# A change to a kernel

A Trainium2 kernel in raw Bass. Each change is traced through the code before it is run; then its result is given, and at the end why.

## The inputs

From the reference program:

~~~python
D_MODEL = 1024
BATCH = 1
SEQ = 128
DEPTH = 4
DEC_BATCH = 1
DEC_SEQ = 256
PAST_LEN = 128
GRID_W = 64
N_MIXERS = 4
Q_BLOCK = 128
RMS_EPS = 1e-6
ROPE_THETA = 10000.0
NEG_INF = -1e30
D_FF = 2816
FFN_RES = 0.5
N_MOD = 9
HEAD_DIM = 64
A_HEADS = 16
A_KV_HEADS = 4
A_WINDOW = 128
B_HEADS = 16
B_KV_HEADS = 4
C_HEADS = 16
C_Q_RANK = 384
C_KV_RANK = 256
C_NOPE = 64
C_ROPE = 32
C_V = 64
C_QK = C_NOPE + C_ROPE
D_HEADS = 16
NA_ROWS = 8
NA_COLS = 16
NA_QCOLS = 16
NA_KCOLS = 2 * NA_COLS
N_A = (DEPTH + 3) // 4
N_B = (DEPTH + 2) // 4
N_C = (DEPTH + 1) // 4
N_D = DEPTH // 4
kernel_name = 'hybrid_diffusion_interleaved_step'
~~~

The reference program's inputs, by name, type and shape:

~~~text
x_prompt: float32 [1, 128, 1024]
x_sample: float32 [1, 256, 1024]
cache_a_k: float32 [1, 1, 128, 4, 64]
cache_a_v: float32 [1, 1, 128, 4, 64]
cache_b_k: float32 [1, 1, 128, 4, 64]
cache_b_v: float32 [1, 1, 128, 4, 64]
cache_c_kv: float32 [1, 1, 128, 256]
cache_c_krope: float32 [1, 1, 128, 32]
cache_d_k: float32 [1, 1, 128, 16, 64]
cache_d_v: float32 [1, 1, 128, 16, 64]
c: float32 [1, 1024]
c_ctx: float32 [1024]
mod_w: float32 [4, 1024, 9216]
mod_b: float32 [4, 9216]
norm_ff1: float32 [4, 1024]
norm_mix: float32 [4, 1024]
norm_ff2: float32 [4, 1024]
ff1_w_gu: float32 [4, 1024, 5632]
ff1_w_down: float32 [4, 2816, 1024]
ff2_w_gu: float32 [4, 1024, 5632]
ff2_w_down: float32 [4, 2816, 1024]
a_w_qkv: float32 [1, 1024, 1536]
a_q_norm: float32 [1, 64]
a_k_norm: float32 [1, 64]
a_sink: float32 [1, 16]
a_w_o: float32 [1, 1024, 1024]
b_w_qkv: float32 [1, 1024, 1536]
b_q_norm: float32 [1, 64]
b_k_norm: float32 [1, 64]
b_w_o: float32 [1, 1024, 1024]
c_w_down: float32 [1, 1024, 672]
c_q_lnorm: float32 [1, 384]
c_kv_lnorm: float32 [1, 256]
c_w_uq: float32 [1, 384, 1536]
c_w_ukv: float32 [1, 256, 2048]
c_q_norm: float32 [1, 96]
c_k_norm: float32 [1, 96]
c_w_o: float32 [1, 1024, 1024]
d_w_qkv: float32 [1, 1024, 3072]
d_q_norm: float32 [1, 64]
d_k_norm: float32 [1, 64]
d_rpb: float32 [1, 16, 15, 31]
d_w_o: float32 [1, 1024, 1024]
~~~

## The kernel

This version passes the check below. Parts that the changes do not touch are left out, as marked.

~~~python
from contextlib import ExitStack
import numpy as np
import concourse.bass as bass
from concourse import mybir
ALU = mybir.AluOpType
ACT = mybir.ActivationFunctionType
AX = mybir.AxisListType
F32 = mybir.dt.float32
F32R = mybir.dt.float32r
P = 128
D = 1024
KD = D // P
N_CTX = 128
N_LAT = 256
N_TOK = N_CTX + N_LAT
TT = N_TOK // P
N_MOVE = N_TOK + 2
N_PAST = 128
D_FF = 2816
KF = D_FF // P
DEPTH = 4
N_STAGE = 3 * DEPTH
HD = 64
HEADS = 16
KV_HEADS = 4
GRID_W = 64
GRID_H = N_LAT // GRID_W
A_WINDOW = 128
C_Q_RANK, C_KV_RANK, C_ROPE, C_NOPE = 384, 256, 32, 64
KQ, KC = C_Q_RANK // P, C_KV_RANK // P
C_QK = C_NOPE + C_ROPE
C_DOWN = C_Q_RANK + C_KV_RANK + C_ROPE
NA_ROWS, NA_COLS = 8, 16
RPB_R, RPB_C = 2 * NA_ROWS - 1, 2 * NA_COLS - 1
RPB_PAD = GRID_W - NA_COLS
RPB_W = RPB_C + 2 * RPB_PAD
RMS_EPS = 1e-6
# ... lines 38 to 43 left out
DN_CHUNK = KF * P
WO_STEPS = KD // 2
# ... lines 46 to 53 stand in the diff
SLOT = QKV_CHUNK
N_PART = 9
SLAB_SLOTS = 3
BOOT_PARTS = 2
# ... lines 58 to 62 left out
LATE_SLABS = 3
B_NORM = 7
B_DN = (4, 5)
B_S = (0, 2)
B_PT = (4, 5)
# ... lines 68 to 72 left out
GROUPS = {"A": 4, "B": 4, "C": 8, "D": 8}
HPG = {"A": 4, "B": 4, "C": 2, "D": 2}
KVPG = {"A": 1, "B": 1, "C": 2, "D": 2}
def stage_kind(s):
    return "ABCD"[(s // 3) % 4] if s % 3 == 1 else "F"
# ... lines 78 to 85 left out
CB = chunk_base()
def slab_plan():
    plan, n, rows = {}, BOOT_PARTS * KD + LATE_SLABS, KD * N_PART * DEPTH
# ... lines 89 to 102 left out
def proj_tiles(kind):
    return 4 if kind == "C" else TT
def proj_bank(g, t):
    return (t, B_P - t, B_P)[min(g, 2)]
# ... lines 107 to 135 left out
class Count:
    def __init__(self, sem, start=0):
        self.sem, self.n, self.at = sem, start, {}
    def mark(self, key, times=1):
        self.at[key] = self.n
        self.n += times
    def after(self, key, i=0):
        return self.at[key] + i + 1
class Chain:
    def __init__(self, eng, s):
        self.eng, self.sem, self.base, self.per, self.i, self.local = eng, s, 0, 0, None, 0
# ... lines 147 to 149 left out
    def link(self, ins):
        ins.then_inc(self.sem, 1)
        self.local += 1
        self.eng.wait_ge(self.sem, self.value())
# ... lines 154 to 159 left out
    if kind in "AB":
# ... lines 161 to 164 left out
def build(nc, a, out):
    with ExitStack() as ctx:
        def sb(name, shape, dt=F32):
            return ctx.enter_context(nc.sbuf_tensor(name, shape, dt))[:]
        def sem(name):
            return ctx.enter_context(nc.semaphore(name))
        ps = ctx.enter_context(nc.psum_tensor("ps", [P, 8, 512], F32))[:]
        x = sb("x", [P, KD, N_TOK])
        h_hi = sb("h_hi", [P, KD, N_MOVE], F32R)
        h_lo = sb("h_lo", [P, KD, N_MOVE], F32R)
        w_raw = [sb(f"w_raw{i}", [P, SLOT]) for i in range(2)]
        w_hi = [sb(f"w_hi{i}", [P, SLOT], F32R) for i in range(2)]
        w_lo = [sb(f"w_lo{i}", [P, SLOT], F32R) for i in range(2)]
        ident = sb("ident", [P, P])
# ... lines 179 to 198 left out
        w_split_hi = Count(sem("w_split_hi"))
        w_split_lo = Count(sem("w_split_lo"), 2)
        w_used = Count(sem("w_used"), 2)
# ... lines 202 to 210 left out
        x_updated = Count(sem("x_updated"), 2)
# ... lines 212 to 226 left out
        h_ready = Count(sem("h_ready"))
        proj_made = Count(sem("proj_made"))
        raw_ready = Count(sem("raw_ready"))
        rsq_ready = Count(sem("rsq_ready"))
        hms_ready = Count(sem("hms_ready"))
        hrs_ready = Count(sem("hrs_ready"))
# ... lines 233 to 242 left out
        o_made = Count(sem("o_made"))
        ot_hi_ready = Count(sem("ot_hi_ready"))
# ... lines 245 to 250 stand in the diff
        c_hi_ready = sem("c_hi_ready")
        c_t_ready = sem("c_t_ready")
        bias_in = [sem("bias_in0"), sem("bias_in1")]
        out_done = sem("out_done")
        kv_out = sem("kv_out")
        pe_step, act_step, dve_step, pool_step = (sem(n) for n in ("pe_step", "act_step", "dve_step", "pool_step"))
# ... lines 257 to 259 left out
        for s in range(N_STAGE):
# ... lines 261 to 265 left out
            if kind == "F":
                for c in (act_ready, a_ready, u_ready, silu_ready, act_hi_ready, prod_ready):
                    c.mark(s, GU_STEPS)
                rbc_ready.mark(s)
# ... lines 270 to 278 stand in the diff
                    rsq_ready.mark((s, g))
                    hms_ready.mark((s, g))
                    hrs_ready.mark((s, g))
# ... lines 282 to 306 left out
        tiles = {}
        for kind in "FABCD":
            with ExitStack() as own:
# ... lines 310 to 328 left out
                if kind == "C":
# ... lines 330 to 334 left out
                    cdn = v["cdn"].rearrange("p t c -> p (t c)")
                    v["sqq"] = cdn[:, 0:6 * C_QK].rearrange("p (t h c) -> p t h c", t=TT, h=2)
                    v["sqk"] = cdn[:, 6 * C_QK:6 * C_QK + 8 * C_NOPE].rearrange("p (t h c) -> p t h c", t=4, h=2)
                    early = v["p"][2].rearrange("p h c -> p (h c)")
# ... lines 339 to 344 stand in the diff
                    v["cqT_lo"] = part("cqT_lo", [P, KQ, N_TOK], F32R)
                    v["ckT_hi"] = part("ckT_hi", [P, KC, N_TOK + N_PAST], F32R)
                    v["ckT_lo"] = part("ckT_lo", [P, KC, N_TOK + N_PAST], F32R)
# ... lines 348 to 395 left out
        slab, junk = tiles["F"]["slab"], tiles["F"]["junk"]
# ... lines 397 to 405 left out
        for kind in "ABCD":
# ... lines 407 to 410 left out
        n_down = {"A": 0, "B": 0, "C": 2, "D": 0}
# ... lines 412 to 418 left out
        def width(s, c):
            if c == CB[s + 1] - CB[s]:
                return width(s + 1, 0) if s + 1 < N_STAGE else 0
            if stage_kind(s) == "F":
                return GU_CHUNK if c < GU_STEPS else DN_CHUNK
            return chunk_src(s, c)[1]
# ... lines 425 to 430 left out
        def _(sp):
# ... lines 432 to 455 left out
            for s in range(N_STAGE):
                f = 2 * (s // 3) + (s % 3 == 2)
                if stage_kind(s) == "F":
                    for c in range(GU_STEPS + DN_STEPS):
# ... lines 460 to 465 left out
                        if c == 1 and s % 3 == 2:
                            sp.wait_ge(x_updated.sem, x_updated.after(s - 1, KD - 1))
                            sp.wait_ge(kv_out, kv_sent[s])
# ... lines 469 to 475 left out
                else:
                    for c in range(CB[s + 1] - CB[s]):
                        src, n = chunk_src(s, c)
                        load_w(CB[s] + c - c % 2, c % 2, n, src)
                        if c == 0:
# ... lines 481 to 489 stand in the diff
            pool.memset(neghalf[:], -0.5).then_inc(pool_step, 1)
            pool.wait_ge(pool_step, 2)
            def power(dst, src, ready, key, done):
                pool.wait_ge(ready.sem, ready.after(key))
                n = src.shape[1]
                pool.tensor_tensor(dst, src, neghalf[:, 0:n], ALU.pow).then_inc(done.sem, 1)
            for s in range(N_STAGE):
# ... lines 497 to 501 left out
                pool.wait_ge(w_used.sem, w_used.at[s])
# ... lines 503 to 506 left out
                def load_bias(g):
                    if g >= 2:
                        pool.wait_ge(max_ready.sem, max_ready.after((s, g - 2, 1)))
                    for rl in range(2):
                        for h in range(2):
                            src = a["d_rpb"]
                            at = ((2 * g + h) * RPB_R + 5 - rl) * RPB_W
# ... lines 514 to 516 left out
                                           ).then_inc(bias_in[g % 2], 16)
                if kind == "D":
# ... lines 519 to 534 stand in the diff
                        kw = KVPG[kind] * HD
                        pool.wait_ge(qn_ready.sem, qn_ready.after((s, g)))
                        key = v["kout"][:] if kind == "D" else v["qn"][:, 0, HPG[kind] * HD:HPG[kind] * HD + kw]
                        pool.dma_start(out[f"new_{kind.lower()}_k"][:, g * kw:(g + 1) * kw], key).then_inc(kv_out, 16)
                        pool.dma_start(out[f"new_{kind.lower()}_v"][:, g * kw:(g + 1) * kw],
                                       v["raw"][g % 4][:, 0, QKV_W - kw:QKV_W]).then_inc(kv_out, 16)
            pool.wait_ge(kv_out, kv_sent[N_STAGE - 1])
        @block.tensor
        def _(pe):
            chain = Chain(pe, pe_step)
            pe.sem_inc(w_used.sem, 2)
# ... lines 546 to 589 left out
            def dn_step(s, m, par, first=False):
                c = GU_STEPS + m
                pe.wait_ge(w_split_hi.sem, w_split_hi.after(s, c))
                pe.wait_ge(x_updated.sem, x_updated.at[s] + m - 1)
                if first:
                    pe.wait_ge(act_ready.sem, act_ready.after(s, KF - 3))
                for k in range(KF):
                    if first and k >= KF - 2:
                        pe.wait_ge(act_ready.sem, act_ready.after(s, k))
                    for y in (act_hi, act_lo):
                        pe.matmul(ps[:, B_DN[par], 0:N_TOK], w_hi[par][:, k * P:(k + 1) * P],
                                  y[:, k * N_TOK:(k + 1) * N_TOK], start=(k == 0 and y is act_hi), stop=False)
                pe.wait_ge(w_split_lo.sem, w_split_lo.after(s, c))
                for k in range(KF):
# ... lines 604 to 634 stand in the diff
                if t == 0 and k0 == 0:
                    pe.wait_ge(w_split_hi.sem, w_split_hi.after(s, c))
                    pe.wait_ge(w_split_lo.sem, w_split_lo.after(s, c))
                if g >= 2 and k0 == 0:
                    n = raw_ready.at[(s, g)] + t
                    pe.wait_ge(raw_ready.sem, n)
                project(s, g, t, range(k0, k1))
            def first_projection(s):
                kind = stage_kind(s)
# ... lines 644 to 652 stand in the diff
                kind = stage_kind(s)
                v = tiles[kind]
                g = p // per_pair(kind)
                pe.wait_ge(qn_ready.sem, qn_ready.after((s, g)))
                if p == 0:
                    pe.wait_ge(raw_ready.sem, raw_ready.after((s, 1), proj_tiles(kind) - 1))
                if p >= 2:
                    pe.wait_ge(pt_ready.sem, pt_ready.after((s, p - 2, 1), 1))
                for i, (what, n, w) in enumerate(qkt_types(kind, p)):
                    bank = B_PT[i % 2]
                    if i >= 2:
                        pe.wait_ge(qkt_ready.sem, qkt_ready.after((s, p), i - 2))
                    if kind == "C":
                        col = n + (2 if what == "k" else 0)
# ... lines 667 to 733 left out
                def turned(i, col):
                    return v["pt"][2 * (b % 2) + i][:, col:col + P]
# ... lines 736 to 761 left out
            def compress(s):
                v = tiles["C"]
                for c in range(2):
                    w = C_DOWN_COLS[c]
                    pe.wait_ge(w_split_hi.sem, w_split_hi.after(s, c))
                    pe.wait_ge(w_split_lo.sem, w_split_lo.after(s, c))
                    if c == 0:
                        for k in range(KD):
                            pe.wait_ge(h_ready.sem, h_ready.after(s, k))
                            for t in range(TT):
                                for i, (lh, rh) in enumerate(((h_hi, w_hi), (h_hi, w_lo), (h_lo, w_hi))):
                                    mm = pe.matmul(ps[:, C_BANKS[0][t], 0:w], lh[:, k, t * P:(t + 1) * P],
                                                   rh[0][:, k * w:(k + 1) * w],
                                                   start=(k == 0 and i == 0), stop=(k == KD - 1 and i == 2))
# ... lines 776 to 793 stand in the diff
                for c in range(2):
                    for k in range(KD):
# ... lines 796 to 807 left out
                rows = ident.rearrange("p (n c) -> p n c", n=4)[:, :, 0:2]
# ... lines 809 to 815 left out
            for s in range(N_STAGE):
# ... lines 817 to 835 left out
                            dn_step(s, i + par, par)
                    continue
# ... lines 838 to 846 stand in the diff
                    first, last = ahead(kind, b)
                    if b < BATCHES:
# ... lines 849 to 880 left out
        def _(act):
            chain = Chain(act, act_step)
            def split_hi(n, par, w):
                act.wait_ge(w_landed[par], landed(n))
                act.wait_ge(w_used.sem, n + par + 1)
                act.activation(w_hi[par][:, 0:w], w_raw[par][:, 0:w], ACT.Copy).then_inc(w_split_hi.sem, 1)
# ... lines 887 to 907 left out
            def square(s, m, par):
                act.wait_ge(x_updated.sem, x_updated.after(s, m))
                act.activation(sq[par][:, 0:N_TOK], x[:, m, :], ACT.Square).then_inc(sq_ready.sem, 1)
                if s % 3:
                    if s + 1 < N_STAGE:
                        next_hi(s + 1, m)
# ... lines 914 to 930 left out
            def raw(s, g, t):
# ... lines 932 to 934 left out
                if last:
                    act.wait_ge(w_used.sem, w_used.after(s, n_down[kind] + g))
                else:
                    act.wait_ge(proj_made.sem, proj_made.after((s, g), t))
                if t == 0 and g >= 4 and kind != "C":
                    act.wait_ge(kv_out, kv_sent[s, g - 4])
                bank = ps[:, proj_bank(g, t), :]
                if kind != "C":
# ... lines 943 to 950 stand in the diff
                kind = stage_kind(s)
                v = tiles[kind]
                act.wait_ge(raw_ready.sem, raw_ready.after((s, g), proj_tiles(kind) - 1))
                if kind != "C":
                    if g >= 1:
                        done = hms_ready if kind == "D" else qn_ready
                        act.wait_ge(done.sem, done.after((s, g - 1)))
                    nn = (HPG[kind] + KVPG[kind]) * HD
                    act.activation(v["nrm"][:], v["raw"][g % 4][:, :, 0:nn], ACT.Square).then_inc(rsq_ready.sem, 1)
                    return
                if g == 0:
# ... lines 962 to 968 stand in the diff
                v = tiles[kind]
                for i, (what, n, w) in enumerate(qkt_types(kind, p)):
                    act.wait_ge(qkt_made.sem, qkt_made.after((s, p), i))
                    dst = v["kt" if what == "k" else "qt"][0:w, n, :]
                    src = ps[0:w, B_PT[i % 2], 0:dst.shape[1]]
                    if kind in "AB":
                        act.activation(dst, src, ACT.Copy).then_inc(qkt_ready.sem, 1)
                    else:
                        j = 0 if what == "q" else 1
                        act.activation(dst, src, ACT.Copy, scale=v["gT"][0:w, j:j + 1]).then_inc(qkt_ready.sem, 1)
# ... lines 979 to 989 left out
            def latent_probabilities(s, b):
# ... lines 991 to 999 left out
                if kind == "A":
                    act.wait_ge(sink_shifted.sem, sink_shifted.after((s, p, x)))
                    ins = act.activation(st[:, 3, 0:n], st[:, 3, 0:n], ACT.Exp)
                ins.then_inc(exp_ready.sem, 1)
            def p_copy(s, b):
# ... lines 1005 to 1007 left out
                if b >= 2:
                    act.wait_ge(o_made.sem, o_made.at[(s, p, x)] - 1)
                for i in range(2):
                    act.wait_ge(pt_made.sem, pt_made.after((s, p, x), i))
                    act.activation(tiles[kind]["pt"][2 * (b % 2) + i][:, 0:w], ps[:, B_PT[i], 0:w],
                                   ACT.Copy).then_inc(pt_ready.sem, 1)
            def o_hi(s, p):
                act.wait_ge(o_made.sem, o_made.after((s, p, 1)))
                act.activation(turned_out(stage_kind(s), p)[0], ps[:, B_O, 0:N_TOK],
# ... lines 1017 to 1040 stand in the diff
                        act.wait_ge(ssq_ready.sem, ssq_ready.after(-1, m - 2))
                    act.activation(sq[m % 2][:, 0:N_TOK], x[:, m, :], ACT.Square).then_inc(sq_ready.sem, 1)
# ... lines 1043 to 1045 left out
            for c in range(2):
                act.activation(cond[:, c, :].rearrange("p (b c) -> p b c", b=2), ps[:, 2 * c:2 * c + 2, :],
                               ACT.Copy).then_inc(cond_ready, 1)
# ... lines 1049 to 1052 left out
            act.activation(boot_rows, ps[:, B_BOOT[0], 0:BOOT_W], ACT.Copy).then_inc(boot_rows_ready, 1)
            for m in range(KD):
                next_hi(0, m)
            for s in range(N_STAGE):
# ... lines 1057 to 1076 left out
                n_g, nd = GROUPS[kind], n_down[kind]
                last = proj_tiles(kind) - 1
                def split_chunk(c):
                    if width(s, c):
# ... lines 1081 to 1087 stand in the diff
                split_chunk(nd + 2)
                for t in range(last + 1):
# ... lines 1090 to 1092 left out
                for b in range(BATCHES + 3):
                    done = [[(g, t) for g, t, k0, k1, at_end in fills(kind, b) if k1 == KD and at_end == late]
# ... lines 1095 to 1122 left out
                    if half in (0, 1):
                        c = nd + n_g + 1
                        split_hi_half(CB[s] + c - c % 2, c % 2, width(s, c), half)
                    g, i = divmod(b, 2 * per_pair(kind))
# ... lines 1127 to 1136 stand in the diff
            for c in (w_split_lo, u_ready, act_ready, x_updated):
                dve.sem_inc(c.sem, 2)
            dve.sem_inc(ssq_ready.sem, 1)
            def split_lo(n, par, w):
                dve.wait_ge(w_split_hi.sem, n + par + 1)
                dve.tensor_tensor(w_lo[par][:, 0:w], w_raw[par][:, 0:w], w_hi[par][:, 0:w],
                                  ALU.subtract).then_inc(w_split_lo.sem, 1)
# ... lines 1144 to 1296 left out
            def head_sums(s, g):
                kind = stage_kind(s)
# ... lines 1299 to 1316 stand in the diff
                v = tiles[kind]
                if kind == "D":
                    return
                if kind == "C":
                    ctx = v["qraw"][g % 2][:, 0, :, C_NOPE:C_QK]
                    lat = v["qraw"][g % 2][:, 1:TT, :, C_NOPE:C_QK]
                    gain = v["g"][:, 0, C_NOPE:C_QK].unsqueeze(1).to_broadcast([P, 2, C_ROPE])
                    chain.link(dve.tensor_tensor(ctx, ctx, gain, ALU.mult))
                    pair = "p t h (e two) -> p t h e two"
                    sg = v["sg"].rearrange("p t (e two) -> p t e two", two=2)
                    for e in range(2):
                        by = sg[:, :, :, e].unsqueeze(2).to_broadcast([P, 2, 2, C_ROPE // 2])
                        chain.link(dve.tensor_tensor(v["rope"].rearrange(pair, two=2)[:, :, :, :, e],
                                                     lat.rearrange(pair, two=2)[:, :, :, :, 1 - e], by, ALU.mult))
                    chain.link(dve.tensor_tensor(lat, lat, v["cg"][:].unsqueeze(2).to_broadcast([P, 2, 2, C_ROPE]),
                                                 ALU.mult))
                    chain.link(dve.tensor_tensor(lat, lat, v["rope"][:], ALU.add))
                    return
                nn = (HPG[kind] + KVPG[kind]) * HD
                raw, z = v["raw"][g % 4][:, :, 0:nn], v["nrm"]
                pair = "p t (e two) -> p t e two"
                dve.tensor_tensor(z[:, 0, :], raw[:, 0, :], v["g"][:], ALU.mult)
                for e in range(2):
                    dve.tensor_tensor(v["rope"].rearrange(pair, two=2)[:, :, :, e],
                                      raw[:, 1:TT].rearrange(pair, two=2)[:, :, :, 1 - e],
# ... lines 1342 to 1347 stand in the diff
                qn = v["qn"]
                dve.wait_ge(hrs_ready.sem, hrs_ready.after((s, g)))
                if g >= 1:
# ... lines 1351 to 1360 stand in the diff
                                      ALU.mult).then_inc(qn_ready.sem, 1)
                    return
                if g >= 1:
                    dve.wait_ge(kv_out, kv_sent[s, g - 1])
                nh = HPG[kind] + KVPG[kind]
                src = v["raw"][g % 4][:, :, 0:nh * HD] if kind == "D" else v["nrm"][:]
                r = v["hrs"][:, 0:TT * nh].rearrange("p (t h) -> p t h", h=nh).unsqueeze(3)
                chain.link(dve.tensor_tensor(qn[:, :, 0:nh * HD].rearrange("p t (h d) -> p t h d", h=nh),
                                             src.rearrange("p t (h d) -> p t h d", h=nh),
                                             r.to_broadcast([P, TT, nh, HD]), ALU.mult))
                if kind == "D":
                    cols = slice(HPG[kind] * HD, nh * HD)
                    dve.tensor_tensor(v["kout"][:], qn[:, 0, cols], v["g"][:, cols], ALU.mult).then_inc(qn_ready.sem, 1)
                else:
                    dve.tensor_copy(qn[:, :, nh * HD:(nh + 1) * HD], qn[:, :, (nh - 1) * HD:nh * HD]
                                    ).then_inc(qn_ready.sem, 1)
            def rotary_key():
                v = tiles["C"]
# ... lines 1379 to 1431 left out
            def inverse(s, b):
# ... lines 1433 to 1442 left out
                parts = ([(0, P)] if x == 0 else []) + [(at, N_LAT + N_PAST)]
                for j, (col, w) in enumerate(parts):
                    part = pr[:, :, col:col + w]
                    ins = dve.tensor_tensor(part, part, r[:, 2 * j:2 * j + 2].unsqueeze(2).to_broadcast([P, 2, w]),
                                            ALU.mult)
                ins.then_inc(p_scaled.sem, 1)
            def o_lo(s, p):
                hi, lo = turned_out(stage_kind(s), p)
                dve.wait_ge(ot_hi_ready.sem, ot_hi_ready.after((s, p)))
# ... lines 1452 to 1481 stand in the diff
            chain.link(dve.memset(rbc[:, N_TOK:N_MOVE], 1.0))
            bias_and_scale()
# ... lines 1484 to 1489 left out
            for s in range(N_STAGE):
# ... lines 1491 to 1508 left out
                n_g, nd, per = GROUPS[kind], n_down[kind], per_pair(kind)
                def split_chunk(c):
                    if width(s, c):
                        split_lo(CB[s] + c - c % 2, c % 2, width(s, c))
# ... lines 1513 to 1523 stand in the diff
                    g, i = divmod(b, 2 * per)
                    norm_next = g + 1 < n_g
# ... lines 1526 to 1550 left out
                for c in range(WO_STEPS):
                    for b in range(2):
                        m = 2 * c + b
                        if b == 0:
# ... lines 1555 to 1563 stand in the diff
    def arr(name):
        return np.asarray(inputs[name])
    def rows(w, *shape):
# ... lines 1567 to 1587 left out
        parts = [w[:, :, i:i + n].reshape(KD, P, groups, n // groups)
                 for i, n in ((0, nq), (nq, nk), (nq + nk, nk))]
        return np.concatenate(parts, axis=3).transpose(2, 1, 0, 3).reshape(groups, P, QKV_CHUNK)
# ... lines 1591 to 1601 left out
    for kind in "ab":
# ... lines 1603 to 1637 left out
    first = np.clip(qc - NA_COLS // 2, 0, GRID_W - NA_COLS)
# ... lines 1639 to 1645 left out
    arrays, ins = {}, {}
# ... lines 1647 to 1649 left out
        ins[name] = nc.dram_tensor(f"in_{name}", v.shape, F32, kind="ExternalInput").ap()
# ... lines 1651 to 1661 left out
~~~

## The check

Each version is built for the chip and then run in the instruction-level simulator with its race detector on. The run must end, and the outputs must be finite and agree with the reference within bounds. A version can fail by a data race, a semaphore race, a deadlock, NaN or inf, wrong values, a read of memory that it has not written, or a refusal by the build. The simulator fills memory that was never written with NaN and refuses most reads of bytes that still belong to an earlier tile.

## Change 1, to the kernel above

~~~diff
--- before.py
+++ after.py
@@ -46,8 +46,8 @@
 WO_CHUNK = KD * 2 * P
 QKV_W = 384
 QKV_CHUNK = KD * QKV_W
-C_BANKS = ((0, 1, 2), (3, 6, 7))
-CT_BANKS = (0, 1, 2, 3, 5)
+C_BANKS = ((0, 1, 2), (3, 4, 5))
+CT_BANKS = (0, 1, 2, 3, 4)
 C_DOWN_COLS = (C_Q_RANK, C_KV_RANK + C_ROPE)
 C_UQ_W, C_UKV_W = 2 * C_QK, 2 * 2 * HD
 C_UP_CHUNK = KQ * C_UQ_W + KC * C_UKV_W
@@ -245,6 +245,11 @@
         ot_ready = Count(sem("ot_ready"))
         wo_half = Count(sem("wo_half"))
         c_raw_ready = sem("c_raw_ready")
+        c_kv_made = sem("c_kv_made")
+        c_q_made = sem("c_q_made")
+        c_q_sq_ready = sem("c_q_sq_ready")
+        c_q_ms_ready = Count(sem("c_q_ms_ready"))
+        c_q_rs_ready = Count(sem("c_q_rs_ready"))
         c_rstd_ready = Count(sem("c_rstd_ready"))
         c_norm_ready = Count(sem("c_norm_ready"))
         c_t_made = sem("c_t_made")
@@ -270,9 +275,11 @@
                 shift_hi_ready.mark(s)
             else:
                 if kind == "C":
-                    for key in ("ms", "kr", "cq"):
+                    for key in ("q ms", "q", "kv ms", "kr", "kv"):
                         c_norm_ready.mark(key)
-                    c_rstd_ready.mark("ms")
+                    for c in (c_rstd_ready, c_q_ms_ready, c_q_rs_ready):
+                        c.mark("q ms")
+                    c_rstd_ready.mark("kv ms")
                 for g in range(GROUPS[kind]):
                     proj_made.mark((s, g), proj_tiles(kind) - 1)
                     raw_ready.mark((s, g), proj_tiles(kind))
@@ -339,6 +346,8 @@
                     v["cache"] = early[:, 0:KC * N_PAST].rearrange("p (k t) -> p k t", k=KC)
                     v["kr"] = early[:, KC * N_PAST:KC * N_PAST + 4 * C_ROPE].rearrange("p (t c) -> p t c", t=4)
                     v["junk"] = v["p"][0][:, 0, 0:C_Q_RANK]
+                    v["sq0"] = v["p"][0].rearrange("p h c -> p (h c)")[:, C_Q_RANK:C_Q_RANK + 6 * C_QK].rearrange(
+                        "p (t h c) -> p t h c", t=TT, h=2)
                     v["cms"] = part("cms", [P, 2, TT])
                     v["crs"] = part("crs", [P, 2, TT])
                     v["cqT_hi"] = part("cqT_hi", [P, KQ, N_TOK], F32R)
@@ -481,9 +490,10 @@
                             for n in last_slabs:
                                 load_slab(n)
                             last_slabs = []
-            sp.wait_ge(x_updated.sem, x_updated.after(N_STAGE - 1, KD - 1))
-            sp.dma_start(out["y"], x[:]).then_inc(out_done, 16)
-            sp.wait_ge(out_done, 16)
+            for m in range(KD):
+                sp.wait_ge(x_updated.sem, x_updated.after(N_STAGE - 1, m))
+                sp.dma_start(out["y"][:, m, :], x[:, m, :]).then_inc(out_done, 16)
+            sp.wait_ge(out_done, 16 * KD)
         @block.gpsimd
         def _(pool):
             pool.memset(ones[:], 1.0).then_inc(pool_step, 1)
@@ -519,16 +529,20 @@
                     load_bias(0)
                     load_bias(1)
                 if kind == "C":
-                    power(v["crs"].rearrange("p a b -> p (a b)"), v["cms"].rearrange("p a b -> p (a b)"),
-                          c_norm_ready, "ms", c_rstd_ready)
-                    pool.wait_ge(c_norm_ready.sem, c_norm_ready.after("cq"))
+                    for c, key in enumerate(("q ms", "kv ms")):
+                        power(v["crs"][:, c, :], v["cms"][:, c, :], c_norm_ready, key, c_rstd_ready)
+                    pool.wait_ge(c_norm_ready.sem, c_norm_ready.after("kv"))
                     pool.wait_ge(mixer_in, n_loads[kind])
                     for name, src in (("new_c_kv", v["cdn"][:, 0, C_Q_RANK:C_Q_RANK + C_KV_RANK]),
                                       ("new_c_krope", v["cdn"][:, 0, C_Q_RANK + C_KV_RANK:C_DOWN])):
                         pool.dma_start(out[name], src).then_inc(kv_out, 16)
                 for g in range(GROUPS[kind]):
                     nh = {"A": 15, "B": 15, "C": 14, "D": 12}[kind]
-                    power(v["hrs"][:, 0:nh], v["hms"][:, 0:nh], hms_ready, (s, g), hrs_ready)
+                    at = 0
+                    if kind == "C" and g == 0:
+                        at = 2 * TT
+                        power(v["hrs"][:, 0:at], v["hms"][:, 0:at], c_q_ms_ready, "q ms", c_q_rs_ready)
+                    power(v["hrs"][:, at:nh], v["hms"][:, at:nh], hms_ready, (s, g), hrs_ready)
                     if kind == "D" and 1 <= g and g + 1 < GROUPS[kind]:
                         load_bias(g + 1)
                     if kind != "C":
@@ -604,31 +618,22 @@
                     mm = pe.matmul(ps[:, B_DN[par], 0:N_TOK], w_lo[par][:, k * P:(k + 1) * P],
                                    act_hi[:, k * N_TOK:(k + 1) * N_TOK], start=False, stop=(k == KF - 1))
                 mm.then_inc(w_used.sem, 1)
-            def split_product(bank, cols, left, right, n, rows=P):
-                for k in range(n):
-                    for i, (lh, rh) in enumerate(((0, 0), (0, 1), (1, 0))):
-                        mm = pe.matmul(ps[0:rows, bank, cols[0]:cols[1]], left(lh, k), right(rh, k),
-                                       start=(k == 0 and i == 0), stop=(k == n - 1 and i == 2))
-                return mm
             def project(s, g, t, ks):
                 kind = stage_kind(s)
-                v = tiles[kind]
+                if kind == "C":
+                    if t < TT:
+                        up(s, g, t, "q")
+                    done(s, g, t, up(s, g, t, "kv"))
+                    return
                 par = (n_down[kind] + g) % 2
-                rh = (w_hi[par], w_lo[par])
-                if kind != "C":
-                    parts = [((h_hi, h_lo), 0, QKV_W, 0, KD)]
-                else:
-                    parts = [((v["ckT_hi"], v["ckT_lo"]), KQ * C_UQ_W, C_UKV_W, C_UQ_W, KC)]
-                    if t < TT:
-                        parts = [((v["cqT_hi"], v["cqT_lo"]), 0, C_UQ_W, 0, KQ)] + parts
-                for lh, at, w, col, n in parts:
-                    for k1 in range(n) if kind == "C" else ks:
-                        for i, (x1, x2) in enumerate(((0, 0), (0, 1), (1, 0))):
-                            mm = pe.matmul(ps[:, proj_bank(g, t), col:col + w], lh[x1][:, k1, t * P:(t + 1) * P],
-                                           rh[x2][:, at + k1 * w:at + (k1 + 1) * w],
-                                           start=(k1 == 0 and i == 0), stop=(k1 == n - 1 and i == 2))
-                if kind == "C" or ks[-1] == KD - 1:
-                    mm.then_inc(*((w_used.sem, 1) if t == proj_tiles(kind) - 1 else (proj_made.sem, 1)))
+                rh = (w_hi, w_lo)
+                for k in ks:
+                    for i, (x1, x2) in enumerate(((h_hi, 0), (h_hi, 1), (h_lo, 0))):
+                        mm = pe.matmul(ps[:, proj_bank(g, t), 0:QKV_W], x1[:, k, t * P:(t + 1) * P],
+                                       rh[x2][par][:, k * QKV_W:(k + 1) * QKV_W],
+                                       start=(k == 0 and i == 0), stop=(k == KD - 1 and i == 2))
+                if ks[-1] == KD - 1:
+                    done(s, g, t, mm)
             def projection(s, g, t, k0=0, k1=KD, late=False):
                 kind = stage_kind(s)
                 c = n_down[kind] + g
@@ -644,9 +649,8 @@
                 c = n_down[kind]
                 pe.wait_ge(w_split_hi.sem, w_split_hi.after(s, c))
                 pe.wait_ge(w_split_lo.sem, w_split_lo.after(s, c))
-                for k in (None,) if kind == "C" else range(KD):
-                    if k is not None:
-                        pe.wait_ge(h_ready.sem, h_ready.after(s, k))
+                for k in range(KD):
+                    pe.wait_ge(h_ready.sem, h_ready.after(s, k))
                     for t in range(proj_tiles(kind)):
                         project(s, 0, t, (k,))
             def turn_qk(s, p):
@@ -776,18 +780,54 @@
                         mm.then_inc(w_used.sem, 1)
                         continue
                     for t in range(TT):
-                        mm = split_product(
-                            C_BANKS[c][t], (0, w),
-                            lambda i, k: (h_hi, h_lo)[i][:, k, t * P:(t + 1) * P],
-                            lambda i, k: (w_hi, w_lo)[i][c][:, k * w:(k + 1) * w], KD)
-                    mm.then_inc(w_used.sem, 1)
-                pe.wait_ge(c_norm_ready.sem, c_norm_ready.after("cq"))
-                for n in range(KQ + KC):
+                        for k in range(KD):
+                            if t == TT - 1 and k == KD // 2:
+                                turn_latent(range(KQ), "q")
+                            for i, (lh, rh) in enumerate(((h_hi, w_hi), (h_hi, w_lo), (h_lo, w_hi))):
+                                mm = pe.matmul(ps[:, C_BANKS[1][t], 0:w], lh[:, k, t * P:(t + 1) * P],
+                                               rh[1][:, k * w:(k + 1) * w],
+                                               start=(k == 0 and i == 0), stop=(k == KD - 1 and i == 2))
+                        mm.then_inc(*((c_kv_made, 1) if t < TT - 1 else (w_used.sem, 1)))
+            def turn_latent(rows, what):
+                pe.wait_ge(c_norm_ready.sem, c_norm_ready.after(what))
+                for n in rows:
                     for t in range(TT):
                         mm = pe.transpose(ps[:, CT_BANKS[n], t * P:(t + 1) * P],
-                                          v["cdn"][:, t, n * P:(n + 1) * P], ident[:])
+                                          tiles["C"]["cdn"][:, t, n * P:(n + 1) * P], ident[:])
                     mm.then_inc(c_t_made, 1)
-                pe.wait_ge(c_t_ready, KQ + KC + 1)
+            def first_groups(s):
+                nd = n_down["C"]
+                for g in range(2):
+                    pe.wait_ge(w_split_hi.sem, w_split_hi.after(s, nd + g))
+                    pe.wait_ge(w_split_lo.sem, w_split_lo.after(s, nd + g))
+                    if g == 0:
+                        pe.wait_ge(c_t_ready, KQ)
+                    for t in range(TT if g == 0 else 1):
+                        mm = up(s, g, t, "q")
+                        if g == 0:
+                            mm.then_inc(c_q_made, 1)
+                turn_latent(range(KQ, KQ + KC), "kv")
+                up(s, 1, 1, "q")
+                pe.wait_ge(c_t_ready, KQ + 1 + KC)
+                for t in range(4):
+                    done(s, 0, t, up(s, 0, t, "kv"))
+                up(s, 1, 2, "q")
+                for t in range(4):
+                    done(s, 1, t, up(s, 1, t, "kv"))
+            def up(s, g, t, what):
+                v = tiles["C"]
+                par = (n_down["C"] + g) % 2
+                lh, at, w, col, n = ((v["cqT_hi"], v["cqT_lo"]), 0, C_UQ_W, 0, KQ) if what == "q" else (
+                    (v["ckT_hi"], v["ckT_lo"]), KQ * C_UQ_W, C_UKV_W, C_UQ_W, KC)
+                rh = (w_hi, w_lo)
+                for k in range(n):
+                    for i, (x1, x2) in enumerate(((0, 0), (0, 1), (1, 0))):
+                        mm = pe.matmul(ps[:, proj_bank(g, t), col:col + w], lh[x1][:, k, t * P:(t + 1) * P],
+                                       rh[x2][par][:, at + k * w:at + (k + 1) * w],
+                                       start=(k == 0 and i == 0), stop=(k == n - 1 and i == 2))
+                return mm
+            def done(s, g, t, mm):
+                mm.then_inc(*((w_used.sem, 1) if t == proj_tiles(stage_kind(s)) - 1 else (proj_made.sem, 1)))
             def boot_rows_of_modulation():
                 pe.wait_ge(consts_in, 16)
                 pe.wait_ge(cond_t_ready, 2)
@@ -838,9 +878,11 @@
                 n_g = GROUPS[kind]
                 if kind == "C":
                     compress(s)
-                first_projection(s)
-                for t in range(proj_tiles(kind)):
-                    projection(s, 1, t)
+                    first_groups(s)
+                else:
+                    first_projection(s)
+                    for t in range(proj_tiles(kind)):
+                        projection(s, 1, t)
                 turn_qk(s, 0)
                 pe.wait_ge(mixer_in, n_loads[kind])
                 for b in range(BATCHES + 3):
@@ -943,8 +985,8 @@
                     act.activation(v["raw"][g % 4][:, t, :], bank[:, 0:QKV_W], ACT.Copy).then_inc(raw_ready.sem, 1)
                     return
                 kv = bank[:, C_UQ_W:C_UQ_W + C_UKV_W].rearrange("p (h x d) -> p h x d", h=2, x=2)
-                if t < TT:
-                    act.activation(v["qraw"][g % 2][:, t].rearrange("p h d -> p (h d)"), bank[:, 0:C_UQ_W], ACT.Copy)
+                if t < TT and g:
+                    raw_queries(g, t)
                 act.activation(v["v"][g % 4][:, t, :].rearrange("p (h d) -> p h d", h=2), kv[:, :, 1, :], ACT.Copy)
                 act.activation(v["kraw"][g % 2][:, t], kv[:, :, 0, :], ACT.Copy).then_inc(raw_ready.sem, 1)
             def squares_of(s, g):
@@ -962,7 +1004,7 @@
                     act.wait_ge(kv_out, kv_sent[s, 0])
                 else:
                     act.wait_ge(hms_ready.sem, hms_ready.after((s, g - 1)))
-                act.activation(v["sqq"], v["qraw"][g % 2][:], ACT.Square)
+                    act.activation(v["sqq"], v["qraw"][g % 2][:], ACT.Square)
                 act.activation(v["sqk"], v["kraw"][g % 2][:], ACT.Square).then_inc(rsq_ready.sem, 1)
             def qk_copies(s, p):
                 kind = stage_kind(s)
@@ -1017,24 +1059,44 @@
                                ACT.Copy).then_inc(ot_hi_ready.sem, 1)
             def compress(s):
                 v = tiles["C"]
-                for c in range(2):
-                    if c == 1:
-                        split_hi(CB[s] + 2, 0, width(s, 2))
-                    act.wait_ge(w_used.sem, w_used.after(s, c))
+                def down(c, t):
                     w, at = C_DOWN_COLS[c], C_Q_RANK * c
-                    for t in range(TT):
-                        chain.link(act.activation(v["cdn"][:, t, at:at + w], ps[:, C_BANKS[c][t], 0:w], ACT.Copy))
-                    for t in range(TT):
-                        w = (C_Q_RANK, C_KV_RANK)[c]
-                        chain.link(act.activation(v["junk"][:, 0:w], v["cdn"][:, t, at:at + w], ACT.Square,
-                                                  accum_out=v["cms"][:, c, t:t + 1]))
-                act.sem_inc(c_raw_ready, 1)
-                for n in range(KQ + KC):
+                    src, n = ps[:, C_BANKS[c][t], :], (C_Q_RANK, C_KV_RANK)[c]
+                    act.activation(v["cdn"][:, t, at:at + w], src[:, 0:w], ACT.Copy)
+                    chain.link(act.activation(v["junk"][:, 0:n], src[:, 0:n], ACT.Square,
+                                              accum_out=v["cms"][:, c, t:t + 1]))
+                def turned(n):
                     act.wait_ge(c_t_made, n + 1)
                     dst = v["cqT_hi"][:, n, :] if n < KQ else v["ckT_hi"][:, n - KQ, 0:N_TOK]
                     act.activation(dst, ps[:, CT_BANKS[n], 0:N_TOK], ACT.Copy).then_inc(c_hi_ready, 1)
+                act.wait_ge(w_used.sem, w_used.after(s, 0))
+                for t in range(TT):
+                    down(0, t)
+                act.sem_inc(c_raw_ready, 1)
                 act.wait_ge(mixer_in, n_loads["C"])
                 act.activation(v["ckT_hi"][:, :, N_TOK:N_TOK + N_PAST], v["cache"][:], ACT.Copy).then_inc(c_hi_ready, 1)
+                split_hi(CB[s] + 2, 0, width(s, 2))
+                for t in range(TT - 1):
+                    act.wait_ge(c_kv_made, t + 1)
+                    down(1, t)
+                for n in range(KQ):
+                    turned(n)
+                act.wait_ge(w_used.sem, w_used.after(s, 1))
+                down(1, TT - 1)
+                act.sem_inc(c_raw_ready, 1)
+                split_hi(CB[s] + 2, 1, width(s, 3))
+                for t in range(TT):
+                    act.wait_ge(c_q_made, t + 1)
+                    raw_queries(0, t)
+                    ins = act.activation(v["sq0"][:, t].rearrange("p h d -> p (h d)"),
+                                         ps[:, proj_bank(0, t), 0:C_UQ_W], ACT.Square)
+                ins.then_inc(c_q_sq_ready, 1)
+                for n in range(KQ, KQ + KC):
+                    turned(n)
+            def raw_queries(g, t):
+                v = tiles["C"]
+                return act.activation(v["qraw"][g % 2][:, t].rearrange("p h d -> p (h d)"),
+                                      ps[:, proj_bank(g, t), 0:C_UQ_W], ACT.Copy)
             def squares():
                 for m in range(KD):
                     if m >= 2:
@@ -1081,7 +1143,6 @@
                         split_hi(CB[s] + c - c % 2, c % 2, width(s, c))
                 if kind == "C":
                     compress(s)
-                    split_chunk(nd + 1)
                 for t in range(last + 1):
                     raw(s, 0, t)
                 squares_of(s, 0)
@@ -1127,10 +1188,10 @@
                     if i == 2 * per_pair(kind) - 1 and g + 2 < n_g:
                         squares_of(s, g + 2)
                 for c in range(WO_STEPS):
-                    for b in range(2):
-                        square(s, 2 * c + b, b)
+                    square(s, 2 * c, 0)
                     if c < WO_STEPS - 1:
                         split_chunk(nd + n_g + c + 2)
+                    square(s, 2 * c + 1, 1)
         @block.vector
         def _(dve):
             chain = Chain(dve, dve_step)
@@ -1299,18 +1360,19 @@
                 v = tiles[kind]
                 dve.wait_ge(rsq_ready.sem, rsq_ready.after((s, g)))
                 if kind == "C":
-                    for z, n, at in ((v["sqq"], 6, 0), (v["sqk"], 8, 6)):
+                    for z, n, at in ((v["sqq"], 6, 0), (v["sqk"], 8, 6))[1 if g == 0 else 0:]:
                         chain.link(dve.tensor_reduce(v["hms"][:, at:at + n].rearrange("p (t h) -> p t h", h=2), z,
                                                      AX.X, ALU.add))
                     k = v["hms"][:, 6:14].rearrange("p (t h) -> p t h", h=2)
                     chain.link(dve.tensor_tensor(k, k, v["krsq"][:].unsqueeze(2).to_broadcast([P, 4, 2]), ALU.add))
-                    n, width = 14, C_QK
+                    first, n, width = 6 if g == 0 else 0, 14, C_QK
                 else:
+                    first = 0
                     nh = HPG[kind] + KVPG[kind]
                     n, width = TT * nh, HD
                     chain.link(dve.tensor_reduce(v["hms"][:, 0:n].rearrange("p (t h) -> p t h", h=nh),
                                                  v["nrm"].rearrange("p t (h d) -> p t h d", h=nh), AX.X, ALU.add))
-                hms = v["hms"][:, 0:n]
+                hms = v["hms"][:, first:n]
                 dve.tensor_scalar(hms, hms, 1.0 / width, RMS_EPS, ALU.mult, ALU.add).then_inc(hms_ready.sem, 1)
             def rotate_heads(s, g):
                 kind = stage_kind(s)
@@ -1342,6 +1404,12 @@
                                       v["sg"].rearrange(pair, two=2)[:, :, :, e], ALU.mult)
                 chain.link(dve.tensor_tensor(z[:, 1:TT], raw[:, 1:TT], v["cg"][:], ALU.mult))
                 chain.link(dve.tensor_tensor(z[:, 1:TT], z[:, 1:TT], v["rope"][:], ALU.add))
+            def by_latent_head(at, n, w):
+                return tiles["C"]["hrs"][:, at:at + n].rearrange("p (t h) -> p t h", h=2).unsqueeze(3).to_broadcast(
+                    [P, n // 2, 2, w])
+            def scale_queries(g):
+                v = tiles["C"]
+                dve.tensor_tensor(v["qn"][:, 0:TT, 0:2, :], v["qraw"][g % 2][:], by_latent_head(0, 6, C_QK), ALU.mult)
             def scale_heads(s, g):
                 kind = stage_kind(s)
                 v = tiles[kind]
@@ -1351,10 +1419,9 @@
                     p = g * per_pair(kind) - 1
                     dve.wait_ge(qkt_made.sem, qkt_made.after((s, p), len(qkt_types(kind, p)) - 1))
                 if kind == "C":
-                    def by(at, n, w):
-                        return v["hrs"][:, at:at + n].rearrange("p (t h) -> p t h", h=2).unsqueeze(3).to_broadcast(
-                            [P, n // 2, 2, w])
-                    dve.tensor_tensor(qn[:, 0:TT, 0:2, :], v["qraw"][g % 2][:], by(0, 6, C_QK), ALU.mult)
+                    if g:
+                        scale_queries(g)
+                    by = by_latent_head
                     dve.tensor_tensor(qn[:, :, 2:4, 0:C_NOPE], v["kraw"][g % 2][:], by(6, 8, C_NOPE), ALU.mult)
                     dve.tensor_tensor(qn[:, :, 2:4, C_NOPE:C_QK],
                                       v["krr"][:].unsqueeze(2).to_broadcast([P, 4, 2, C_ROPE]), by(6, 8, C_ROPE),
@@ -1452,30 +1519,43 @@
                 dve.tensor_tensor(lo, ps[:, B_O, 0:N_TOK], hi, ALU.subtract).then_inc(ot_ready.sem, 1)
             def compress(s):
                 v = tiles["C"]
-                split_lo(CB[s] + 2, 0, width(s, 2))
-                dve.wait_ge(c_raw_ready, 1)
-                for c, n in enumerate((C_Q_RANK, C_KV_RANK)):
-                    ins = dve.tensor_scalar(v["cms"][:, c, :], v["cms"][:, c, :], 1.0 / n, RMS_EPS, ALU.mult, ALU.add)
-                    if c == 0:
-                        chain.link(ins)
-                ins.then_inc(c_norm_ready.sem, 1)
-                dve.tensor_copy(v["kr"][:, 0:TT, :], v["cdn"][:, :, C_Q_RANK + C_KV_RANK:C_DOWN]
-                                ).then_inc(c_norm_ready.sem, 1)
-                dve.wait_ge(c_rstd_ready.sem, 1)
-                for c, (i, j) in enumerate(((0, C_Q_RANK), (C_Q_RANK, C_Q_RANK + C_KV_RANK))):
+                def mean(c, n, key):
+                    dve.wait_ge(c_raw_ready, c + 1)
+                    dve.tensor_scalar(v["cms"][:, c, :], v["cms"][:, c, :], 1.0 / n, RMS_EPS, ALU.mult,
+                                      ALU.add).then_inc(c_norm_ready.sem, 1)
+                def normed(c, i, j, key):
+                    dve.wait_ge(c_rstd_ready.sem, c_rstd_ready.after(key))
                     for t in range(TT):
                         ins = dve.scalar_tensor_tensor(out=v["cdn"][:, t, i:j], in0=v["cdn"][:, t, i:j],
                                                        scalar=v["crs"][:, c, t:t + 1], in1=v["gd"][:, i:j],
                                                        op0=ALU.mult, op1=ALU.mult)
-                ins.then_inc(c_norm_ready.sem, 1)
-                for n in range(KQ + KC):
-                    dve.wait_ge(c_hi_ready, n + 1)
+                    ins.then_inc(c_norm_ready.sem, 1)
+                def turned(n):
+                    dve.wait_ge(c_hi_ready, n + 2)
                     hi, lo = ((v["cqT_hi"][:, n, :], v["cqT_lo"][:, n, :]) if n < KQ else
                               (v["ckT_hi"][:, n - KQ, 0:N_TOK], v["ckT_lo"][:, n - KQ, 0:N_TOK]))
                     dve.tensor_tensor(lo, ps[:, CT_BANKS[n], 0:N_TOK], hi, ALU.subtract).then_inc(c_t_ready, 1)
-                dve.wait_ge(c_hi_ready, KQ + KC + 1)
+                mean(0, C_Q_RANK, "q ms")
+                normed(0, 0, C_Q_RANK, "q ms")
+                split_lo(CB[s] + 2, 0, width(s, 2))
+                for n in range(KQ):
+                    turned(n)
                 dve.tensor_tensor(v["ckT_lo"][:, :, N_TOK:N_TOK + N_PAST], v["cache"][:],
                                   v["ckT_hi"][:, :, N_TOK:N_TOK + N_PAST], ALU.subtract).then_inc(c_t_ready, 1)
+                mean(1, C_KV_RANK, "kv ms")
+                dve.tensor_copy(v["kr"][:, 0:TT, :], v["cdn"][:, :, C_Q_RANK + C_KV_RANK:C_DOWN]
+                                ).then_inc(c_norm_ready.sem, 1)
+                split_lo(CB[s] + 2, 1, width(s, 3))
+                normed(1, C_Q_RANK, C_Q_RANK + C_KV_RANK, "kv ms")
+                dve.wait_ge(c_q_sq_ready, 1)
+                hms = v["hms"][:, 0:2 * TT]
+                chain.link(dve.tensor_reduce(hms.rearrange("p (t h) -> p t h", h=2), v["sq0"], AX.X, ALU.add))
+                dve.tensor_scalar(hms, hms, 1.0 / C_QK, RMS_EPS, ALU.mult, ALU.add).then_inc(c_q_ms_ready.sem, 1)
+                for n in range(KQ, KQ + KC):
+                    turned(n)
+                rotate_heads(s, 0)
+                dve.wait_ge(c_q_rs_ready.sem, c_q_rs_ready.after("q ms"))
+                scale_queries(0)
                 rotary_key()
             dve.memset(cond_t[:], 0.0).then_inc(cond_t_ready, 1)
             chain.link(dve.memset(ssq[:], 0.0))
@@ -1513,11 +1593,14 @@
                 mixer_constants(s)
                 if kind == "C":
                     compress(s)
-                    split_chunk(nd + 1)
-                head_sums(s, 0)
-                split_chunk(nd + 2)
-                rotate_heads(s, 0)
-                scale_heads(s, 0)
+                    head_sums(s, 0)
+                    scale_heads(s, 0)
+                    split_chunk(nd + 2)
+                else:
+                    head_sums(s, 0)
+                    split_chunk(nd + 2)
+                    rotate_heads(s, 0)
+                    scale_heads(s, 0)
                 if kind == "D":
                     head_bias(s, 0)
                 for b in range(BATCHES + 3):
@@ -1555,9 +1638,9 @@
                             residual(s, m, wo_bank(m), wo_half.sem, wo_half.after(s, c))
                         else:
                             residual(s, m, wo_bank(m), w_used.sem, w_used.after(s, nd + n_g + c))
+                            if c < WO_STEPS - 1:
+                                split_chunk(nd + n_g + c + 2)
                         add_squares(s, m, b)
-                    if c < WO_STEPS - 1:
-                        split_chunk(nd + n_g + c + 2)
 def kernel(**inputs):
     import concourse.bacc as bacc
     from concourse.bass_utils import run_bass_kernel_spmd
~~~

### Trace

1. Hunks in order.
- `C_BANKS` becomes ((0,1,2),(3,4,5)) and `CT_BANKS` (0,1,2,3,4).
- Five semaphores are added: `c_kv_made`, `c_q_made`, `c_q_sq_ready`, `c_q_ms_ready`, `c_q_rs_ready`.
- `c_norm_ready` gets five keys and `c_rstd_ready` two.
- `sq0` is a view in `p[0]`, flat columns 384 to 960.
- SP stores `y` in eight pieces.
- Pool does `power` per half of `cms`, and a separate one over `hms[:, 0:6]`.
- PE drops `split_product`, adds `turn_latent`, `first_groups`, `up`, `done`.
- ACT and DVE `compress` are rewritten; `squares_of`, `head_sums` and `scale_heads` skip queries at g = 0.
- In the output-projection steps, ACT and DVE move `split_chunk` earlier.

2. Counts. `c_norm_ready` marks q ms, q, kv ms, kr, kv, so the values are 1 to 5. DVE increments in `mean(0)`, `normed(0)`, `mean(1)`, the `kr` copy, `normed(1)`: the same order. `c_rstd_ready` gives 1 and 2, and Pool's loop produces them so. `c_hi_ready` on ACT: cache 1, q turns 2 to 4, kv turns 5 and 6. DVE waits `n + 2`: 2, 3, 4, then 5, 6. `c_t_ready`: q 1 to 3, cache 4, kv 5 and 6; PE waits `KQ` = 3 and `KQ + 1 + KC` = 6. Each is incremented by one engine only, so no wait can be met by a foreign increment.

3. Does the order deadlock? PE finishes chunk 0, then kv tiles 0 and 1 (`c_kv_made` 1, 2), then half of tile 2, then waits for "q". ACT has done `down(0, 0..2)` and incremented `c_raw_ready`; DVE `mean(0)`, Pool and `normed(0)` need nothing later from PE. PE turns q, finishes tile 2 and raises `w_used`. ACT had waited only for `c_kv_made` 2 and then the turns; it next takes `w_used.after(s, 1)`. DVE's `split_lo(CB[s] + 2, 0, ...)` needs ACT's split of chunk 2, issued before the kv tiles and gated on `w_used` for chunk 0. PE's q products need `c_t_ready` 3 and chunk 2, both reached. PE then waits for chunk 3's `split_lo`: DVE reaches it after `mean(1)`, which needs `c_raw_ready` 2 from ACT before ACT waits on `c_q_made`. PE raised `c_q_made` 1 to 3 before that chunk-3 wait. "kv" follows from Pool and DVE. DVE's wait on `c_q_sq_ready` comes after `normed(1)`, so PE's kv turns are free. Pool reaches `c_q_ms_ready` after "kv" and its DMAs. No cycle.

4. PSUM banks. `B_P` is on a left-out line, but groups 0 and 1 of the passing code run over four tiles without a wait between them on group 0's reads, so banks 0 to 3 and `B_P - t` must be disjoint, which fits only 7, 6, 5, 4. `turn_latent` for q writes 0, 1, 2 after "q", which follows ACT's reads through `c_raw_ready` 1. The open kv group is in bank 5, another zero region. q products overwrite 0, 1, 2 after `c_t_ready` 3, so both readers are finished. kv turns write 3 and 4 after "kv", hence after `down(1, 2)`.

5. Could PE write kv columns of bank t while ACT reads its query columns? `done(s, 0, t, up(s, 0, t, "kv"))` follows `c_t_ready` 6, which needs `c_hi_ready` 6, which ACT raises after `raw_queries` and the squares. ScalarE's queue is strict FIFO by the Trainium skill's PSUM page, and the copies precede that instruction. The kv group's start clears bits over the bank but not data, the same page says, and the query group has stopped by then. Group 1's queries wait in 7, 6, 5 untouched until their kv products; bank 5's latent was read by ACT before `c_raw_ready` 2, and bank 4 (tile 3) is free at `c_t_ready` 6.

6. `down` now squares straight from PSUM, so the missing link after the `cdn` copy breaks no read-after-write. The linked square follows the copy on the FIFO, and `junk` reuse is linked. Columns 384 up of `cdn` are written while DVE and PE use 0 to 384: disjoint.

7. Is `sq0` in bounds and fully written? `inverse` slices [0, 128) and then 384 more columns of two heads for x = 0, so `p[0]` spans at least 512 if the second part starts after the first: 1024 flat, above 960. Its exact shape is left out. Tiles 0, 1, 2 are all written before `c_q_sq_ready`; `junk` occupies 0 to 384. The later exponentials in `p[0]` depend on qn, behind DVE's reduction.

8. Head statistics at g = 0. DVE writes `hms[:, 0:6]`, Pool fills `hrs[:, 0:6]`, and DVE waits `c_q_rs_ready` before `scale_queries(0)`. `head_sums` then writes only 6 to 14, n = 8, with `at` = 6 in Pool: the same range. `rotate_heads` ends on a link, so `scale_queries` reads a settled `qraw[0]`. `qn_ready` comes later on DVE. The constants `cg`, `sg`, `g` stand behind a wait not printed, but `gd` is used even earlier in `normed`.

9. `sqk` overwrites `cdn` from 576: ACT waits `kv_out` for the two DMAs, and `c_t_made` 5 covers PE's reads. DVE's `kr` copy precedes "kv", therefore those turns. Closed. `sqq` at g = 1 waits `hms_ready`.

10. Chunk bookkeeping: `split_hi(CB[s] + 2, 1, ...)` replaces `split_chunk(nd + 1)`, and both engines drop the latter. `w_used` rises at compress 0, compress 1, group 0 tile 3, group 1 tile 3, each after the chunk's last product. For g >= 2 `project` still emits both products and one increment.

11. Output steps: ACT splits between the squares; DVE splits after residual b = 1, before `add_squares`. The split needs `w_used`, which PE raises independently; ACT's second square needs `x_updated`, already issued by DVE ahead of its split. `sq[par]` reuse remains behind `x_updated`. The y stores each wait for their own m, and only the full 128 is awaited, as the DMA page requires.

12. `split_product` is gone; printed users are replaced, and any in left-out lines cannot be judged. The riskiest new access is kv products entering banks 0 to 2 beside ACT's query reads, closed by `pe.wait_ge(c_t_ready, KQ + 1 + KC)`. The forecast is that the run ends with matching values.

Verdict before the run: it passes the check (chance of passing: 83 in 100).

### Result

The version passed the check. It also gave the right result on a Trainium2 chip.

## Why change 1 passed

A near version failed with a data race:

~~~text
RaceCondition: Single-core race (core 0)
READ(C_qraw0) without proper synchronization with prior op WRITE(C_qraw0) which is Activation instruction #973, but this READ is only synchronized with Activation instructions through #971.
Prior Instruction I-11864 : ACT Activation wait:S[c_q_made]>=1 out=[dt.float32@C_qraw0_set:[[576, 128], [1, 192]]] in=[dt.float32@ps_set:[[4096, 128], [1, 192]], 0, 1, 0] func=ActivationFunctionType.Copy 
Current Instruction I-11869 : ACT Activation out=[dt.float32@C_p0_set+384:[[1024, 128], [1, 576]]] in=[dt.float32@C_qraw0_set:[[576, 128], [1, 576]], 0, 1, 0] func=ActivationFunctionType.Square  update:S[act_step]++1
~~~

From that version to this one:

~~~diff
--- before.py
+++ after.py
@@ -1089,6 +1089,7 @@
                     act.wait_ge(c_q_made, t + 1)
                     raw_queries(0, t)
-                chain.link(act.activation(v["sq0"], v["qraw"][0][:], ACT.Square))
-                act.sem_inc(c_q_sq_ready, 1)
+                    ins = act.activation(v["sq0"][:, t].rearrange("p h d -> p (h d)"),
+                                         ps[:, proj_bank(0, t), 0:C_UQ_W], ACT.Square)
+                ins.then_inc(c_q_sq_ready, 1)
                 for n in range(KQ, KQ + KC):
                     turned(n)
~~~

The most fragile place is the first group's squares, issued on ACT beside the `raw_queries(0, t)` copies. Each square reads `ps[:, proj_bank(0, t), 0:C_UQ_W]`, the same PSUM columns as the copy. It therefore reads nothing the copy wrote, and ACT needs no wait between the two.

The near version squared `v["qraw"][0][:]`. Its message names the copy with `wait:S[c_q_made]>=1`, which writes the first 192 elements of `C_qraw0`, and the 576-element square that reads them. That read was synchronized only through Activation #971, while the copy is #973. The copy carried no increment and ACT waited on none.

The deciding rule comes from the message: earlier issue on ACT does not make an SBUF result safe for ACT's next read. The Trainium skill's VectorE page measures one such ScalarE case as stale, an accumulator output used as the next op's `scale`. How this near version behaves on a chip was not run.

The copy's other reader, DVE, waits on `c_q_sq_ready`. That is raised by the last square, after all three copies on a queue the PSUM page calls strict FIFO.

The trace in hindsight. The gap is that steps 5 to 8 never ask whether the `sq0` square depends on the `qraw` copy before it. Step 6 states the needed reason, "squares straight from PSUM", but only for `down`. Step 12 picks the bank reuse at `c_t_ready` 6 as the riskiest access; that is a real risk, and it closes. Step 4 inferred `B_P` from bank disjointness, and step 7 left the shape of `p[0]` open. The message gives a row of 1024 elements, so 384 + 576 = 960 fits. Step 8's `cg`, `sg` and `g` rested on an unprinted wait; the passing run reported no fault there.

To carry over. When a change adds an ACT instruction right after an ACT copy, check whether it reads the copy's SBUF output or the copy's own source. The first needs a wait on the copy's completion or an explicit drain between the two; the second, for that read, does not.
